# A change to a kernel

A Trainium2 kernel in raw Bass. Each change is traced through the code before it is run; then its result is given, and at the end why.

## The inputs

From the reference program:

~~~python
D_MODEL = 1024
BATCH = 1
SEQ = 512
DEPTH = 2
CHUNK = 64
HEAD_DIM = 64
GROUP_WIDTH = D_MODEL // 4
N_HEADS = GROUP_WIDTH // HEAD_DIM
ROPE_THETA = 10000.0
NEG_INF = -1e30
A_PREV_CHUNKS = 8
REL_CLIP = 128
MLA_NOPE_DIM = HEAD_DIM
MLA_ROPE_DIM = HEAD_DIM // 2
MLA_V_DIM = HEAD_DIM
MLA_Q_RANK = 192
MLA_KV_RANK = 128
Q_BLOCK = 128
SWA_WINDOW = 128
SWA_PREV_CHUNKS = SWA_WINDOW // CHUNK
SWA_KV_HEADS = 2
MEM_LEN = 256
MEM_HEADS = 4
SPLIT_WIDTHS = (
    GROUP_WIDTH, GROUP_WIDTH, GROUP_WIDTH, GROUP_WIDTH,
    MLA_Q_RANK, MLA_KV_RANK, MLA_ROPE_DIM, GROUP_WIDTH,
    GROUP_WIDTH, SWA_KV_HEADS * HEAD_DIM, SWA_KV_HEADS * HEAD_DIM, GROUP_WIDTH,
    GROUP_WIDTH, GROUP_WIDTH,
)
PROJ_WIDTH = sum(SPLIT_WIDTHS)
MIX_WIDTH = D_MODEL
FOURIER_WIDTH = MIX_WIDTH // 2
N_HEADS_2 = (MIX_WIDTH - FOURIER_WIDTH) // HEAD_DIM
N_KV_HEADS = 2
KV_GROUP = N_HEADS_2 // N_KV_HEADS
WINDOW = 128
BLOCK = 128
D_FF = 2816
CONV_WIDTH = 3
EPS = 1e-6
def setup_inputs(seed=0):
    out = dict(first_inputs(seed))
    for name, value in second_inputs(seed + 1).items():
        if name != "x":
            out[name + "_2"] = value
    return out
def setup_inputs(seed=0):
    import zlib
    import numpy as np
    out = dict(_drawn_inputs(seed))
    spreads = {}
    factors = {'rel_bias': 5.623,
     'mla_q_norm': 8.0,
     'w_uq': 2.736,
     'mla_kv_norm': 8.0,
     'swa_sinks': 8.0,
     'norm1_2': 3.302,
     'b_fourier_2': 3.193,
     'q_norm_2': 7.105,
     'k_norm_2': 7.786,
     'sink_2': 8.0,
     'g_fourier_out_2': 6.106,
     'g_attn_out_2': 5.27,
     'norm2_2': 5.481,
     'conv_b_2': 5.363}
    for name, (base, spread) in spreads.items():
        noise = np.random.default_rng([zlib.crc32(name.encode()), seed]).standard_normal(out[name].shape)
        drawn = base * np.exp(spread * noise) if base else spread * noise
        out[name] = __import__('jax').numpy.asarray(drawn.astype(out[name].dtype))
    for name, factor in factors.items():
        out[name] = (out[name] * factor).astype(out[name].dtype)
    return out
~~~

## The kernel

This version passes the check below. Parts that the changes do not touch are left out, as marked.

~~~python
from contextlib import ExitStack
import numpy as np
import concourse.bass as bass
from concourse import mybir
ALU = mybir.AluOpType
ACT = mybir.ActivationFunctionType
AX = mybir.AxisListType
F32 = mybir.dt.float32
F32R = mybir.dt.float32r
I32 = mybir.dt.int32
P = 128
DEPTH = 2
TOK = 512
DM = 1024
KD = DM // P
TT = TOK // P
HD = 64
# ... lines 18 to 22 left out
SLOT = 2 * 2 * 516
FOLDED = 256
SIN_COLS, EDGE_ROW = 2 * SEQF, 2 * SEQF + 2 * FOLDED
FOLD_COLS = 2 * TOK
UP_WIDTH = 2 * KD * P
HALF_SLOT = KD * P
ALPHA = (2.0 * DEPTH) ** 0.25
NEG = -1e30
RING = 4
PIECES = 8
SCALE_B = float((HD + HD // 2) ** -0.5)
B1_CHUNKS = 19
B2_FIRST, B2_CHUNKS = DEPTH * B1_CHUNKS, 12 + 12 + 8 + 10 + 8
def mem_chunk(l, half):
    return 2 * half + 1 if l == 0 else l * B1_CHUNKS + half
def b1_chunk(l, k):
    return 2 * k if l == 0 and k < 2 else l * B1_CHUNKS + 2 + k
def b2_chunk(l, k):
# ... lines 41 to 47 stand in the diff
        if l:
            row = b2_chunk(0, 12) + 12 * (l - 1)
            segs.append((b2_chunk(l, 0), 2, SLOT, "mixed", row, True, 1))
            segs.append((b2_chunk(l, 2), 5, SLOT, "mixed", row + 2, True, PIECES))
            segs.append((b2_chunk(l, 7), 1, SLOT, "mixed", row + 7, "fold", PIECES))
            segs.append((b2_chunk(l, 8), 4, SLOT, "mixed", row + 8, True, PIECES))
        c = b2_chunk(l, 12)
        for n, (f0, nf) in enumerate(HALVES):
            early = 2 if n == 0 else 0
            if early:
                segs.append((c, early, UP_WIDTH, "up", l * FT, True, PIECES))
            segs.append((c + early, nf - early, UP_WIDTH, "up", l * FT + f0 + early, True, 1))
            segs.append((c + nf, KD, nf * P, f"down{n}", l * KD, True, 1))
            c += nf + KD
    return segs
W_IN_TILES = ["aq0", "aq1", "ak0", "ak1", "av0", "av1", "ag0", "ag1", "mq0", "mq1", "mg0", "mg1",
              "bkv", "bq0", "bq1", "ck", "cq0", "cq1", "cv", None, None, None, "cg0", "cg1", "bg0", "bg1"]
AHEAD = 12
# ... lines 66 to 93 left out
def ring_plan():
    plan, uses, at, places = {}, [0] * 8, [0], [0]
    def take(*names, banks=range(RING)):
        for name in names:
            b = banks[at[0] % len(banks)]
            take_on(b, name)
            at[0] += 1
# ... lines 101 to 117 left out
                    take_on(pair_bank(it), ("T", it["n"]))
            for _ in range(units_in_step(block, t)):
                for name in left.pop(0) if left else []:
                    take_on(n % 2, name)
                    n += 1
        assert not left
    for l in range(DEPTH):
        for s in range(2):
            take(*[("w", l, t) for t in W_IN_TILES[2 * s:2 * s + 2]])
            if l == 0:
                take(*[(("mk", "mv")[s], l, t) for t in range(2)])
        take(*[("w", l, t) for t in W_IN_TILES[4:AHEAD]], ("tv", l, "av0"), ("tv", l, "av1"))
        interleave(pairs_block1(l), b1_units(l), 1)
        take(*[("wout", l, t) for t in range(KD)])
        ahead = l + 1 < DEPTH
        take(*[("mk", l + 1, 0)] * ahead, ("mean_bc", l), *[("mk", l + 1, 1), ("mv", l + 1, 0)] * ahead, ("var", l), ("ln_bc", l),
             *[("mv", l + 1, 1)] * ahead)
# ... lines 135 to 142 stand in the diff
        take(("mix_ms", l), ("yf_bc", l), ("ya_bc", l))
        take(*[("wo", l, t) for t in range(KD)])
        for h, (f0, nf) in enumerate(HALVES):
            for f in range(f0, f0 + nf):
                take(("gate", l, f))
                if f == 1:
                    take_on(5, ("inv_bc", 2 * l + 1))
                take(("val", l, f))
                if f == 0:
                    take_on(4, ("ms", 2 * l + 1))
            take(*[("down", l, h, t) for t in range(KD)])
    return plan
def vector_columns():
    cols, at = {}, 0
    def add(name, n):
        nonlocal at
        cols[name] = (at, n)
# ... lines 160 to 190 left out
def build(nc, dram, out):
# ... lines 192 to 194 left out
    with ctx:
# ... lines 196 to 203 left out
        w_hi = place("w_hi", [P, 2, SLOT], F32R)
        w_stage = place("w_stage", [P, 2, SLOT], F32)
        w_lo = place("w_lo", [P, 2, SLOT], F32R)
        xt = place("xt", [P, KD, TOK], F32)
        xh = place("xh", [P, KD, TOK], F32R)
        xl = place("xl", [P, KD, TOK], F32R)
# ... lines 210 to 215 left out
        ones = place("ones", [P, 1], F32)
# ... lines 217 to 271 left out
        def V(name, k=0, n=1, rows=slice(0, P)):
            c0 = vec_cols[name][0] + k
            return vec[rows, c0:c0 + n]
        banks = [ctx.enter_context(nc.psum_tensor(f"ring{i}", [P, 512], F32)) for i in range(RING)]
        s_bank = [ctx.enter_context(nc.psum_tensor(f"scores{i}", [P, 512], F32)) for i in range(2)]
        o_bank = [ctx.enter_context(nc.psum_tensor(f"outs{i}", [P, 512], F32)) for i in range(2)]
        banks += s_bank + o_bank
        sems = {}
        def S(name):
            if name not in sems:
                sems[name] = ctx.enter_context(nc.semaphore(name))
            return sems[name]
        class Chain:
            def __init__(self, eng, name):
                self.eng, self.sem, self.n, self.i, self.per = eng, S(name), 0, None, 0
            def step(self, ins):
                self.n += 1
                ins.then_inc(self.sem, 1)
# ... lines 290 to 333 left out
        def stream_loop(eng, body, written_out=False):
            for c0, n, width, kind, row, by_act, pieces in segments():
                k = 0
                if n == 2 or c0 == 0:
                    for k in range(2):
                        c = c0 + k
                        body(c % 2, lambda a, c=c: c + a, row + k, lambda a, c=c: c // 2 + a, width, kind, c >= 2, by_act, pieces)
                    k = 2
                pairs = 0 if written_out and kind == "mixed" else (n - k) // 2
                if pairs:
                    with eng.Fori(0, pairs) as i:
                        for s in range(2):
                            c = c0 + k + s
                            body(c % 2, lambda a, c=c: i * 2 + (c + a), i * 2 + (row + k + s),
                                 lambda a, c=c: i + (c // 2 + a), width, kind, True, by_act, pieces)
                for r in range(k + 2 * pairs, n):
                    c = c0 + r
                    body(c % 2, lambda a, c=c: c + a, row + r, lambda a, c=c: c // 2 + a, width, kind, True, by_act, pieces)
        @block.sync
        def _(sp):
# ... lines 354 to 357 left out
            def swaps_behind(c):
                for l in range(DEPTH):
                    if c == b1_chunk(l, 10):
# ... lines 361 to 364 left out
                    if c == b1_chunk(l, 11):
# ... lines 366 to 368 left out
                    if c == b1_chunk(l, 13):
# ... lines 370 to 373 left out
                    if c == b2_chunk(l, 3):
# ... lines 375 to 377 left out
                    if c == b2_chunk(l, 4):
# ... lines 379 to 383 left out
            def load(slot, chunk, row, use, width, kind, reuse, by_act, pieces):
                if reuse:
                    sp.wait_ge(S("w_split"), chunk(-1))
                sp.dma_start(w_stage[:, slot, 0:width], dram[kind][row]).then_inc(S(f"w_landed{slot}"), 16)
# ... lines 388 to 391 left out
                if kind == "mixed":
                    swaps_behind(chunk(0))
            def load_constants():
                sp.dma_start(vec[:, :], dram["vec"]).then_inc(S("vec_loaded"), 16)
                sp.dma_start(pos_i[:, :], bass.AP(dram["pos"].tensor, 0, [[0, P], [1, TOK]])).then_inc(S("pos_loaded"), 16)
                for dst, key in ((ident, "ident"), (ones, "ones")):
# ... lines 398 to 403 left out
        def _(pool):
            pool.wait_ge(S("one_row_set"), 1)
            def split(slot, chunk, row, use, width, kind, reuse, by_act, pieces):
                if not by_act:
                    pool.wait_ge(S(f"w_landed{slot}"), use(0) * 16 + 16)
                    if reuse:
                        pool.wait_ge(S("w_used"), chunk(-1))
                    for n in range(pieces):
                        cols = slice(n * width // pieces, (n + 1) * width // pieces)
                        ins = nc.gpsimd.tensor_tensor(w_hi[:, slot, cols], w_stage[:, slot, cols],
                                                      one_row[:, 0:1].to_broadcast([P, width // pieces]), ALU.mult)
                    ins.then_inc(S("w_hi_done"), 1)
                if not reuse and slot == 0:
                    return
                source = w_stage[:, slot, :]
                if by_act == "fold":
                    source, width = w_fold, 2 * FOLD_COLS
                    pool.wait_ge(S(f"w_landed{slot}"), use(0) * 16 + 16)
                    for n in range(pieces):
                        first = n % (pieces // 2) * 2 * FOLD_COLS // pieces
                        cols = slice(first, first + 2 * FOLD_COLS // pieces)
                        mirrored = slice(FOLD_COLS + first, FOLD_COLS + first + 2 * FOLD_COLS // pieces)
                        ins = nc.gpsimd.tensor_tensor(w_fold[:, mirrored if 2 * n >= pieces else cols], w_stage[:, slot, cols],
                                                      w_stage[:, slot, mirrored], ALU.subtract if 2 * n >= pieces else ALU.add)
                    ins.then_inc(S("w_folded"), 1)
# ... lines 429 to 434 stand in the diff
                ins.then_inc(S("w_split"), 1)
            stream_loop(pool, split)
        @block.tensor
        def _(pe):
            used = [False]
            def begin_chunk(c):
                pe.wait_ge(S("w_split"), c + 1)
                used[0] = not isinstance(c, int) or c >= 1
            def mm(o, lhs, rhs, start, stop, last=False):
                ins = nc.tensor.matmul(o, lhs, rhs, start=start, stop=stop, skip_group_check=True)
                if last:
                    ins.then_inc(S("ring_full"), 1)
                elif used[0]:
                    ins.then_inc(S("w_used"), 1)
                    used[0] = False
                return ins
            def r3(o, lh, ll, rh, rl, start, stop, last=False):
                mm(o, ll, rh, start, False)
                mm(o, lh, rl, False, False)
                mm(o, lh, rh, False, stop, last)
            def acquire(name, i=None, per=0):
                v = ring[name][2]
                if v > 0:
                    pe.wait_ge(freed(name), v if i is None else i * per + v)
                return bank(name)
            def wtile(arr, slot, k, t):
                return arr[:, slot, k * 256 + t * P:k * 256 + t * P + P]
            def proj(name, slot, t, i=None, per=0, ready=None, halves=False, midway=None):
                o = acquire(name, i, per)
                for k in range(KD):
                    if halves and k == 0:
                        pe.wait_ge(S("first_split"), 1)
                    if halves and k == KD // 2:
                        pe.wait_ge(S("w_split"), 1)
                    if midway is not None and k == KD // 2:
                        midway()
                    if ready is not None:
                        pe.wait_ge(S("x_split"), ready + k + 1)
                    r3(o[:, :], wtile(w_hi, slot, k, t), wtile(w_lo, slot, k, t), xh[:, k, :], xl[:, k, :],
                       k == 0, k == KD - 1, k == KD - 1)
            def attention(pairs, l, block, between):
                N = len(pairs)
                for t in range(N + 2):
                    if t < N:
# ... lines 479 to 481 left out
                        for it in pairs[t]:
                            nc.tensor.matmul(acquire(("S", it["n"]))[:, 0:it["nb"] * P], q_of(it), k_of(it, l),
                                             start=True, stop=True, skip_group_check=True).then_inc(S("scores_ready"), 1)
                    if t >= 2:
# ... lines 486 to 493 left out
                        for j in range(it["nb"]):
                            for it in pair:
                                lo = 64 * it["par"]
                                ins = nc.tensor.matmul(o_bank[it["o"] % 2][lo:lo + 64, it["qt"] * P:it["qt"] * P + P], v_of(it, l, j),
                                                       probs_t[:, it["par"], j * P:j * P + P], start=(j == 0), stop=(j == it["nb"] - 1),
                                                       skip_group_check=True)
                                if j == it["nb"] - 1:
                                    ins.then_inc(S("pv_done"), 1)
                    if 1 <= t <= N:
                        for it in pairs[t - 1]:
                            pe.wait_ge(S("exp_done"), it["n"] + 1)
                            o = acquire(("T", it["n"]))
                            for j in range(it["nb"]):
                                ins = nc.tensor.transpose(o[:, j * P:j * P + P], probs[:, it["n"] % 3, j * P:j * P + P], ident[:, :])
                            ins.then_inc(S("ring_full"), 1)
# ... lines 509 to 512 left out
            def spread_heads(o):
                pe.wait_ge(S("inv_ready"), o + 1)
                b = acquire(("bc", o))
                for qt in range(TT):
                    for par in range(2):
                        c = 4 * par + qt
                        ins = nc.tensor.matmul(b[64 * par:64 * par + 64, qt * P:qt * P + P], row_inv[:, o % 2, c:c + 1].to_broadcast([P, HD]),
                                               ident[:, :], start=True, stop=True, skip_group_check=True)
                ins.then_inc(S("ring_full"), 1)
# ... lines 522 to 538 left out
            def mean(name, col, tiles, ready, first=True, last=True):
                o = acquire(name) if first else bank(name)
                for k, x in enumerate(tiles):
                    ready(k)
                    rows = x.shape[0]
                    for t in range(TT):
                        ins = nc.tensor.matmul(o[:, col + t:col + t + 1], x[:, t * P:t * P + P], ones[0:rows, 0:1],
                                               start=(first and k == 0 and t == 0), stop=(k == len(tiles) - 1), skip_group_check=True)
                if last:
                    ins.then_inc(S("ring_full"), 1)
            def spread(name, r, col):
                o = acquire(name)
                for t in range(TT):
                    ins = nc.tensor.transpose(o[:, t * P:t * P + P], r[:, col + t:col + t + 1].to_broadcast([P, P]), ident[:, :])
                ins.then_inc(S("ring_full"), 1)
            def after(name, first):
                return lambda k: pe.wait_ge(S(name), first + k + 1)
            def transpose_all(name, source, x):
                wait_taken(pe, source)
                o = acquire(name)
                for j in range(TT):
                    ins = nc.tensor.transpose(o[:, j * P:j * P + P], x[:, j * P:j * P + P], ident[:, :])
                ins.then_inc(S("ring_full"), 1)
            def later_projections(l, c0):
                def tile(name, parts, c, w):
                    o = acquire(("w", l, name))
                    for k in range(KD):
                        if k > 0 and k % (KD // parts) == 0:
                            yield
                        r3(o[:, :], w_hi[:, c % 2, w(k)], w_lo[:, c % 2, w(k)], xh[:, k, :], xl[:, k, :], k == 0, k == KD - 1, k == KD - 1)
                    yield
                def pair_of_tiles(n, parts=4):
                    c = c0 + n
                    begin_chunk(c)
                    for t in range(2):
                        yield from tile(W_IN_TILES[2 * n + t], parts, c, lambda k: slice(k * 256 + t * P, k * 256 + t * P + P))
                for n in range(AHEAD // 2, CHUNK_CQ):
# ... lines 576 to 578 left out
                mean(("lat_ms", l), 0, [tmp[:, 0, :], tmp[0:64, 1, :]], lambda k: None, last=False)
                mean(("lat_ms", l), 4, [tmp[:, 2, :]], lambda k: None, first=False)
                yield
                c = c0 + CHUNK_CQ
                begin_chunk(c)
# ... lines 584 to 589 left out
                c = c0 + CHUNK_CV
                begin_chunk(c)
                yield from tile("cv", 4, c, lambda k: slice(k * P, k * P + P))
                c = c0 + CHUNK_U
                begin_chunk(c)
                pe.wait_ge(S("lat_split"), 3 * l + 3)
                for h in range(4):
                    o = acquire(("uk", l, h))
                    w = slice(768 + h * 64, 768 + h * 64 + 64)
                    r3(o[0:64, :], w_hi[:, c % 2, w], w_lo[:, c % 2, w], lat_h[:, 2, :], lat_l[:, 2, :], True, True, True)
# ... lines 600 to 603 left out
                for t in range(TT):
                    o = acquire(("uv", l, t))
                    w = slice(768 + 256, 768 + 512)
                    r3(o[:, 0:256], lat_h[:, 2, t * P:t * P + P], lat_l[:, 2, t * P:t * P + P], w_hi[:, c % 2, w], w_lo[:, c % 2, w],
# ... lines 608 to 610 left out
                for h in range(4):
                    o = acquire(("uq", l, h))
                    w = slice(h * 96, h * 96 + 96)
                    w1 = slice(384 + h * 96, 384 + h * 96 + 96)
                    r3(o[0:96, :], w_hi[:, c % 2, w], w_lo[:, c % 2, w], lat_h[:, 0, :], lat_l[:, 0, :], True, False)
                    r3(o[0:96, :], w_hi[0:64, c % 2, w1], w_lo[0:64, c % 2, w1], lat_h[0:64, 1, :], lat_l[0:64, 1, :], False, True, True)
# ... lines 617 to 621 left out
            def u_tile(l, c, t, ch, halves=False):
                o = acquire(("u", l, t, ch))
                for k in range(KD):
                    if halves and k == KD // 2:
                        yield
                    r3(o[:, 0:256], xh[:, k, t * P:t * P + P], xl[:, k, t * P:t * P + P],
                       w_hi[:, c % 2, k * 256:k * 256 + 256], w_lo[:, c % 2, k * 256:k * 256 + 256],
                       k == 0, k == KD - 1, k == KD - 1)
            def fourier(l, c0):
                for n in range(2, 2 * TT):
                    if n == TT:
                        begin_chunk(c0 + 4)
                    yield from u_tile(l, c0 + 3 + n // TT, n % TT, n // TT, halves=True)
                    yield
                c = c0 + 5
                begin_chunk(c)
                def table(arr, t, cs):
                    return arr[:, c % 2, t * 2 * SEQF + cs * SEQF:t * 2 * SEQF + cs * SEQF + SEQF]
                def sequence_transform(cs, i, last=True):
                    pe.wait_ge(S("u_split"), 2 * TT * l + TT * (i + 1))
                    o = acquire(("A", l, cs, i))
                    f = slice(FOLDED * cs + i * P, FOLDED * cs + i * P + P)
                    for t in range(TT):
                        r3(o[:, 0:SEQF], u_h[:, t, f], u_l[:, t, f], table(w_hi, t, cs), table(w_lo, t, cs),
# ... lines 646 to 650 left out
                for t in range(TT):
                    r3(o[0:1, 0:SEQF], u_h[:, t, f], u_l[:, t, f], table(w_hi, t, 0), table(w_lo, t, 0), t == 0, t == TT - 1, t == TT - 1)
# ... lines 653 to 656 left out
                c = c0 + 6
                begin_chunk(c)
                for i in range(2):
                    wait_taken(pe, ("A", l, 1, i))
                for i in range(2):
                    o = acquire(("pq", l, i))
                    for k in range(2):
                        w = slice(SIN_COLS + k * FOLDED + i * P, SIN_COLS + k * FOLDED + i * P + P)
                        r3(o[:, 0:SEQF], w_hi[:, c % 2, w], w_lo[:, c % 2, w], a_h[:, 2 + k, :], a_l[:, 2 + k, :], k == 0, k == 1, k == 1)
# ... lines 666 to 668 left out
                for i in range(3):
                    m = P if i < 2 else 1
                    o = acquire(("pq", l, 2 + i))
                    for k in range(2):
                        w = slice(k * SEQF + i * P, k * SEQF + i * P + m)
                        r3(o[0:m, 0:SEQF], w_hi[:, c % 2, w], w_lo[:, c % 2, w], a_h[:, k, :], a_l[:, k, :], k == 0, False)
                    w = slice(EDGE_ROW + i * P, EDGE_ROW + i * P + m)
                    r3(o[0:m, 0:SEQF], w_hi[0:1, c % 2, w], w_lo[0:1, c % 2, w], a_h[0:1, 2, :], a_l[0:1, 2, :], False, True, True)
                    yield
                c = c0 + 7
                begin_chunk(c)
                for n in range(5):
                    wait_taken(pe, ("pq", l, n))
                for ot in range(4):
                    o = acquire(("yP", l, ot))
                    for k in range(2):
                        w = slice(k * TOK + ot * P, k * TOK + ot * P + P)
                        r3(o[:, 0:SEQF], w_hi[:, c % 2, w], w_lo[:, c % 2, w], pq_h[:, 2 + k, :], pq_l[:, 2 + k, :], k == 0, False)
                    w = slice(FOLD_COLS + ot * P, FOLD_COLS + ot * P + P)
                    r3(o[:, 0:SEQF], w_hi[0:1, c % 2, w], w_lo[0:1, c % 2, w], pq_h[0:1, 4, :], pq_l[0:1, 4, :], False, True, True)
                    yield
                    o = acquire(("yQ", l, ot))
                    for k in range(2):
                        w = slice(FOLD_COLS + k * TOK + ot * P, FOLD_COLS + k * TOK + ot * P + P)
                        r3(o[:, 0:SEQF], w_hi[:, c % 2, w], w_lo[:, c % 2, w], pq_h[:, k, :], pq_l[:, k, :], k == 0, k == 1, k == 1)
                    yield
            def memory(l, half, t):
                c = mem_chunk(l, half)
                if t == 0:
                    begin_chunk(c)
                    pe.wait_ge(S("mem_split"), KD * (l + 1))
                o = acquire((("mk", "mv")[half], l, t))
                for k in range(KD):
                    if half == 0:
                        r3(o[:, 0:MEM], wtile(w_hi, c % 2, k, t), wtile(w_lo, c % 2, k, t), mem_h[:, k, :], mem_l[:, k, :],
                           k == 0, k == KD - 1, k == KD - 1)
                    else:
                        r3(o[:, 0:MEM], mem_h[:, k, t * P:t * P + P], mem_l[:, k, t * P:t * P + P],
                           w_hi[:, c % 2, k * 256:k * 256 + 256], w_lo[:, c % 2, k * 256:k * 256 + 256],
                           k == 0, k == KD - 1, k == KD - 1)
            for l in range(DEPTH):
                for s in range(2):
                    c = b1_chunk(l, s)
                    if c > 0:
                        begin_chunk(c)
                    for t in range(2):
                        proj(("w", l, W_IN_TILES[2 * s + t]), c % 2, t, ready=KD * l if s + t == 0 else None, halves=c + t == 0)
# ... lines 716 to 718 left out
                c0 = b1_chunk(l, 2) - 2
                with pe.Fori(0, AHEAD // 4 - 1) as i:
                    for s in range(2, 4):
                        begin_chunk(i * 2 + (c0 + s))
                        for t in range(2):
                            proj(("w", l, W_IN_TILES[2 * s + t]), (c0 + s) % 2, t, i, 1)
                pe.wait_ge(S("const_loaded"), 16 * 4)
                for t in range(2):
                    transpose_all(("tv", l, f"av{t}"), ("w", l, f"av{t}"), qb[:, t, :])
                attention(PAIRS[l], l, 1, later_projections(l, c0))
                c = c0 + 13
                with pe.Fori(0, 2) as i:
                    for s in range(2):
                        begin_chunk(i * 2 + (c + s))
                        for t in range(2):
                            o = acquire(("wout", l, 2 * s + t), i, 1)
                            for n, k in enumerate(OUT_ORDER):
                                if s + t == 0:
                                    pe.wait_ge(S("mix_split"), KD * l + n + 1)
                                r3(o[:, :], wtile(w_hi, (c + s) % 2, k, t), wtile(w_lo, (c + s) % 2, k, t), xh[:, k, :], xl[:, k, :],
                                   n == 0, n == KD - 1, n == KD - 1)
                ahead = l + 1 < DEPTH
                if ahead:
# ... lines 742 to 748 stand in the diff
                if ahead:
                    memory(l + 1, 0, 1)
                    memory(l + 1, 1, 0)
                mean(("var", l), 0, [g[:, k, :] for k in range(0, KD, 2)], after("centred_sum", KD // 2 * l))
                pe.wait_ge(S("ln_inv"), l + 1)
                spread(("ln_bc", l), rtok, 0)
                if ahead:
                    memory(l + 1, 1, 1)
            for l in range(DEPTH):
                c0 = b2_chunk(l, 0)
# ... lines 759 to 771 stand in the diff
                proj(("v", l), c % 2, 1)
                o = acquire(("hms", l))
                pe.wait_ge(S("head_sq"), 5 * (l + 1))
                pe.wait_ge(S("tables_loaded"), 48)
                for t in (0, 1, 2, 3, 4):
                    g0 = 32 * (t % 4)
                    ins = nc.tensor.matmul(o[g0:g0 + 32, :], head_ones[:, 2:34] if t < 4 else head_ones[:, 0:32], head_sq(t),
                                           start=(t < 4), stop=(t > 0), skip_group_check=True)
                ins.then_inc(S("ring_full"), 1)
                wait_taken(pe, ("v", l))
                o = acquire(("tv2", l))
                for j in range(TT):
                    ins = nc.tensor.transpose(o[:, j * P:j * P + P], tmp[:, 3, j * P:j * P + P], ident[:, :])
                ins.then_inc(S("ring_full"), 1)
                def head_columns():
                    wait_taken(pe, ("hms", l))
                    o = acquire(("hmt", l))
                    for j in range(TT):
                        ins = nc.tensor.transpose(o[:, j * P:j * P + P], probs[:, 0, j * P:j * P + P], ident[:, :])
                    ins.then_inc(S("ring_full"), 1)
                begin_chunk(c0 + 3)
                for _ in u_tile(l, c0 + 3, 0, 0):
                    pass
                head_columns()
                for _ in u_tile(l, c0 + 3, 1, 0):
                    pass
                pe.wait_ge(S("head_inv"), l + 1)
                o = acquire(("k_bc", l))
                for j in range(TT):
                    for h in range(2):
                        ins = nc.tensor.matmul(o[h * HD:h * HD + HD, j * P:j * P + P], head_inv[:, 4, j, h:h + 1].to_broadcast([P, HD]),
                                               ident[:, :], start=True, stop=True, skip_group_check=True)
                ins.then_inc(S("ring_full"), 1)
                attention(PAIRS[DEPTH + l], l, 2, fourier(l, c0))
                mean(("mix_ms", l), 0, y_squares[0:1], after("y_sum", 3 * l + 2), last=False)
                mean(("mix_ms", l), 4, ya_squares[0:1], after("ya_sum", 3 * l + 2), first=False)
# ... lines 808 to 810 left out
                c = c0 + 8
                with pe.Fori(0, 2) as i:
                    for s in range(2):
                        begin_chunk(i * 2 + (c + s))
                        for t in range(2):
                            name = ("wo", l, 2 * s + t)
                            o = acquire(name, i, 1)
                            for k in range(KD):
                                if s + t == 0:
                                    pe.wait_ge(S("mix_split"), KD * (DEPTH + l) + k + 1)
                                r3(o[:, :], wtile(w_hi, (c + s) % 2, k, t), wtile(w_lo, (c + s) % 2, k, t), mix_h[:, k, :], mix_l[:, k, :],
                                   k == 0, k == KD - 1, k == KD - 1)
                c = c0 + 12
                for h, (f0, nf) in enumerate(HALVES):
                    first = 0
                    if h == 0:
                        first = 2
                        begin_chunk(c)
                        proj(("gate", l, 0), c % 2, 0, ready=KD * (DEPTH + 2 * l + 1))
                        proj(("val", l, 0), c % 2, 1)
                        mean(("ms", 2 * l + 1), 0, [g[:, 0, :]], after("sq_sum", (KD - 1) * (2 * l + 2) - 1))
                        begin_chunk(c + 1)
                        proj(("gate", l, 1), (c + 1) % 2, 0)
                        pe.wait_ge(S("norm_inv"), 2 * l + 2)
                        spread(("inv_bc", 2 * l + 1), rtok, 0)
                        proj(("val", l, 1), (c + 1) % 2, 1)
                    with pe.Fori(0, (nf - first) // 2) as i:
                        for s in range(2):
                            f = f0 + first + s
                            begin_chunk(i * 2 + (c + first + s))
                            proj(("gate", l, f), (c + first + s) % 2, 0, i, 1)
                            proj(("val", l, f), (c + first + s) % 2, 1, i, 1)
                    c += nf
                    pe.wait_ge(S("act_split"), FT * l + f0 + nf - 2)
                    with pe.Fori(0, 2) as i:
                        for s in range(4):
                            begin_chunk(i * 4 + (c + s))
                            o = acquire(("down", l, h, s), i, 1)
                            for k in range(nf):
# ... lines 850 to 852 left out
                                r3(o[:, :], w_hi[:, (c + s) % 2, w], w_lo[:, (c + s) % 2, w], act_h[:, k, :], act_l[:, k, :],
# ... lines 854 to 856 left out
        def _(act):
            A = nc.scalar.activation
# ... lines 859 to 865 left out
            def round_chunk(c, width=SLOT, half=None, folded=None):
                first, last = (0, width) if half is None else (half * width // 2, (half + 1) * width // 2)
                source = w_stage[:, c % 2, :] if folded is None else w_fold
                if half != 1:
                    if folded is None:
                        act.wait_ge(S(f"w_landed{c % 2}"), c // 2 * 16 + 16)
                    else:
                        act.wait_ge(S("w_folded"), folded + 1)
                    if c >= 2:
                        act.wait_ge(S("w_used"), c - 1)
                ins = A(w_hi[:, c % 2, first:last], source[:, first:last], ACT.Copy)
                if half != 0:
                    ins.then_inc(S("w_hi_done"), 1)
            for k in range(KD):
                act.wait_ge(S(f"x_loaded{k // 2}"), 16)
                A(xh[:, k, :], xt[:, k, :], ACT.Copy).then_inc(S("x_hi"), 1)
                if k == 1:
                    act.wait_ge(S("w_landed0"), 16)
                    A(w_hi[:, 0, 0:HALF_SLOT], w_stage[:, 0, 0:HALF_SLOT], ACT.Copy).then_inc(S("first_hi"), 1)
                if k == 3:
                    A(w_hi[:, 0, HALF_SLOT:SLOT], w_stage[:, 0, HALF_SLOT:SLOT], ACT.Copy).then_inc(S("w_hi_done"), 1)
            round_chunk(1)
# ... lines 888 to 926 left out
            def split_out(l, n):
                k = OUT_ORDER[n]
                act.wait_ge(S("out_taken"), 8 * l + n + 1)
                A(xh[:, k, :], g[:, k, :], ACT.Copy).then_inc(S("mix_hi"), 1)
# ... lines 931 to 933 left out
            for l in range(DEPTH):
# ... lines 935 to 938 left out
                round_chunk(b1_chunk(l, 0) + 2)
                if l == 0:
                    for t in range(2):
                        take_memory(l, 0, t)
                    round_chunk(mem_chunk(0, 0) + 2)
                for t in range(2):
                    evac(w(f"ak{t}"), ka[:, t, :])
                round_chunk(b1_chunk(l, 1) + 2)
                if l == 0:
                    for t in range(2):
                        take_memory(l, 1, t)
                    round_chunk(mem_chunk(0, 1) + 2)
                for t in range(2):
                    evac(w(f"av{t}"), qb[:, t, :])
                round_chunk(b1_chunk(l, 2) + 2)
# ... lines 954 to 959 left out
                round_chunk(b1_chunk(l, 3) + 2)
                for t in range(2):
                    evac(w(f"mq{t}"), qm[:, t, :], scale=0.125)
                round_chunk(b1_chunk(l, 4) + 2)
# ... lines 964 to 970 left out
                def later_projections():
# ... lines 972 to 976 left out
                    def round_halves(n, c):
                        for half in range(2):
                            yield from until(n + half)
                            round_chunk(c, half=half)
                    for n, k, name, rows, sq_rows in ((3, 2, "bkv", P, P), (7, 0, "bq0", P, P), (11, 1, "bq1", 96, 64)):
                        if name != "bq0":
                            yield from round_halves(n - 3, b1_chunk(l, 7 if name == "bkv" else 8))
# ... lines 984 to 990 left out
                    round_chunk(b1_chunk(l, 9), half=0)
# ... lines 992 to 995 left out
                    round_chunk(b1_chunk(l, 9), half=1)
# ... lines 997 to 1006 left out
                    round_chunk(b1_chunk(l, 10), half=0)
                    yield from until(27)
                    round_chunk(b1_chunk(l, 10), half=1)
                    yield from until(29)
                    evac(w("cv"), qb[:, 2, :])
                    for n in range(2):
                        yield from until(30 + n)
                        round_chunk(b1_chunk(l, 11), half=n)
# ... lines 1015 to 1026 left out
                    yield from round_halves(38, b1_chunk(l, 12))
# ... lines 1028 to 1033 left out
                    yield from round_halves(46, b1_chunk(l, 13))
# ... lines 1035 to 1039 left out
                        split_out(l, n)
                attention(PAIRS[l], l, 1, lambda it: None, lambda it: split_out(l, 7) if it["o"] % 8 == 7 else None, later_projections())
                ahead = l + 1 < DEPTH
                if ahead:
                    load(mem_f[:, :, :], dram["mem"], "mem_loaded")
                    load_bias(l + 1)
                round_chunk(b1_chunk(l, 14))
                round_chunk(b1_chunk(l, 15))
                if ahead:
                    split_memory(l + 1)
                round_chunk(b1_chunk(l, 16))
                if ahead:
                    for half in range(2):
                        round_chunk(mem_chunk(l + 1, half))
                    take_memory(l + 1, 0, 0)
                else:
                    act.wait_ge(S("rope_done"), 11 * DEPTH)
# ... lines 1057 to 1062 stand in the diff
                if ahead:
                    take_memory(l + 1, 0, 1)
                    round_chunk(b1_chunk(l + 1, 0))
                    take_memory(l + 1, 1, 0)
                evac(("var", l), stat[:, 4:8], ACT.Sqrt, cols=slice(0, 4), bias=V("eps5"))
                for k in range(KD):
                    act.wait_ge(S("ln_scaled"), KD * l + k + 1)
                    chain.step(A(xt[:, k, :], xt[:, k, :], ACT.Identity, bias=V(("lnb", l), k)))
                    if l + 1 < DEPTH:
                        A(xh[:, k, :], xt[:, k, :], ACT.Copy).then_inc(S("x_hi"), 1)
                    else:
                        A(xh[:, k, :], xt[:, k, :], ACT.Copy, scale=V(("g1", 0), k)).then_inc(S("x_hi"), 1)
                if ahead:
                    take_memory(l + 1, 1, 1)
                    round_chunk(b1_chunk(l + 1, 1))
                else:
                    for k in range(KD):
                        A(g[:, k, :], xt[:, k, :], ACT.Square).then_inc(S("norm_sq"), 1)
            for l in range(DEPTH):
# ... lines 1082 to 1084 left out
                norm_std(("ms", 2 * l))
                for t in range(5):
# ... lines 1087 to 1089 left out
                    if t in (1, 3):
                        round_chunk(b2_chunk(l, 2 + t // 2))
# ... lines 1092 to 1109 left out
                round_chunk(b2_chunk(l, 4))
                def fourier():
                    for n in range(2, 2 * TT):
                        if n == 2:
                            u_hi(0)
                        if n in (4, 5):
                            round_chunk(b2_chunk(l, 5), half=n - 4)
# ... lines 1117 to 1122 left out
                    round_chunk(b2_chunk(l, 6))
# ... lines 1124 to 1129 left out
                    for n in range(5):
# ... lines 1131 to 1133 left out
                        if n < 2:
                            round_chunk(b2_chunk(l, 7), 2 * FOLD_COLS, half=n, folded=l)
# ... lines 1136 to 1139 left out
                    for ot in range(4):
# ... lines 1141 to 1143 left out
                        if ot == 0:
                            round_chunk(b2_chunk(l, 8), half=0)
                        yield
                        if ot == 0:
                            round_chunk(b2_chunk(l, 8), half=1)
# ... lines 1149 to 1164 left out
                round_chunk(b2_chunk(l, 9))
                def prepare_norm(names, gain, gl, k):
                    wait_taken(act, names(k))
                    A(g[:, k, :], xt[:, k, :], ACT.Square).then_inc(S("norm_sq"), 1)
                    A(xh[:, k, :], xt[:, k, :], ACT.Copy, scale=V((gain, gl), k)).then_inc(S("x_hi"), 1)
                for k in range(KD):
                    prepare_norm(lambda k: ("wo", l, k), "g2", l, k)
                    if k in (1, 3, 5):
                        round_chunk(b2_chunk(l, 10 + k // 2), SLOT if k < 5 else UP_WIDTH)
                round_chunk(b2_chunk(l, 13), UP_WIDTH)
                norm_std(("ms", 2 * l + 1))
                round_chunk(b2_chunk(l, 14), UP_WIDTH)
                def round_weights(i, c, width):
                    act.wait_ge(S(f"w_landed{c % 2}"), i * 16 + (c // 2 * 16 + 16))
                    act.wait_ge(S("w_used"), i * 2 + (c - 1))
                    A(w_hi[:, c % 2, 0:width], w_stage[:, c % 2, 0:width], ACT.Copy).then_inc(S("w_hi_done"), 1)
                c0 = b2_chunk(l, 12)
                for h, (f0, nf) in enumerate(HALVES):
                    def glu(i, first, width):
                        for s in range(2):
                            f = FT * l + f0 + first + s
                            taps = i * 2 + (f0 + first + s)
                            for v, kind in enumerate(("gate", "val")):
                                act.wait_ge(S("normed"), i * 4 + (2 * f + v + 1))
                                A(g[:, 4 * s + 2 + v, :], bank((kind, l, f0 + first + s))[:, :], ACT.Identity, bias=convw[:, l, taps, 4 * v + 3:4 * v + 4],
                                  scale=convw[:, l, taps, 4 * v + 1:4 * v + 2]).then_inc(S("tap_done"), 1)
                            if first > 0 or s > 0 or h > 0:
                                round_weights(i, c0 + first + s + 2, width)
# ... lines 1193 to 1203 left out
                    c0 += nf
                    if h == 0:
                        with act.Fori(0, 3) as i:
                            for s in range(2):
                                round_weights(i, c0 + 2 + s, nf * P)
                        c0 += KD
                        for s in range(2):
                            round_weights(0, c0 + s, UP_WIDTH)
                for k in range(KD):
                    if k + 2 < KD:
                        round_weights(0, c0 + 2 + k, nf * P)
                    if l + 1 < DEPTH:
                        if k + 2 == KD:
                            round_chunk(b2_chunk(l + 1, 0))
                        prepare_norm(lambda k: ("down", l, 1, k), "g1", l + 1, k)
                        if k + 1 == KD:
                            round_chunk(b2_chunk(l + 1, 1))
# ... lines 1221 to 1225 left out
        def _(dve):
# ... lines 1227 to 1237 left out
            for k in range(KD):
                dve.wait_ge(S("x_hi"), k + 1)
                v.tensor_tensor(xl[:, k, :], xt[:, k, :], xh[:, k, :].bitcast(F32), ALU.subtract).then_inc(S("x_split"), 1)
                if k == 1:
                    dve.wait_ge(S("first_hi"), 1)
                    v.tensor_tensor(w_lo[:, 0, 0:HALF_SLOT], w_stage[:, 0, 0:HALF_SLOT], w_hi[:, 0, 0:HALF_SLOT].bitcast(F32),
                                    ALU.subtract).then_inc(S("first_split"), 1)
                if k == 3:
                    dve.wait_ge(S("w_hi_done"), 1)
                    dve.wait_ge(S("first_split"), 1)
                    v.tensor_tensor(w_lo[:, 0, HALF_SLOT:SLOT], w_stage[:, 0, HALF_SLOT:SLOT], w_hi[:, 0, HALF_SLOT:SLOT].bitcast(F32),
# ... lines 1249 to 1341 left out
            def out_lo(l, n):
                k = OUT_ORDER[n]
                dve.wait_ge(S("mix_hi"), 8 * l + n + 1)
                v.tensor_tensor(xl[:, k, :], g[:, k, :], xh[:, k, :].bitcast(F32), ALU.subtract).then_inc(S("mix_split"), 1)
            def square_sum(n, k):
                dve.wait_ge(S("norm_sq"), KD * n + k + 1)
                if k >= 2:
                    dve.wait_ge(S("sq_sum"), (KD - 1) * n + k - 1)
                v.tensor_tensor(g[:, 0, :], g[:, 0, :], g[:, k, :], ALU.add).then_inc(S("sq_sum"), 1)
            x_stage = [1]
            def x_lo(k, gain=None):
                dve.wait_ge(S("x_hi"), KD * x_stage[0] + k + 1)
                if gain is None:
                    ins = v.tensor_tensor(xl[:, k, :], xt[:, k, :], xh[:, k, :].bitcast(F32), ALU.subtract)
                else:
                    ins = v.scalar_tensor_tensor(out=xl[:, k, :], in0=xt[:, k, :], scalar=V(gain, k), in1=xh[:, k, :].bitcast(F32),
                                                 op0=ALU.mult, op1=ALU.subtract)
                ins.then_inc(S("x_split"), 1)
                if k == KD - 1:
                    x_stage[0] += 1
            for l in range(DEPTH):
# ... lines 1363 to 1452 left out
                for k in range(KD):
                    wait_taken(dve, ("wout", l, k))
                    v.tensor_tensor(xt[:, k, :], xt[:, k, :], bank(("mean_bc", l))[:, :], ALU.subtract).then_inc(S("centred"), 1)
# ... lines 1456 to 1458 left out
                dve.wait_ge(S("centred"), KD * (l + 1))
# ... lines 1460 to 1475 left out
            for l in range(DEPTH):
                def norm_inv(n):
                    wait_taken(dve, ("ms", n))
# ... lines 1479 to 1523 left out
                step(v.tensor_tensor(head_inv[:, 0:4, :, :], cells[:, :, :, 0:2],
                                     rtok[:, 4:8].unsqueeze(1).unsqueeze(3).to_broadcast([P, 4, TT, 2]), ALU.mult))
                v.tensor_tensor(head_inv[:, 4, :, :], cells[:, 0, :, 2:4], rtok[:, 4:8].unsqueeze(2).to_broadcast([P, TT, 2]),
# ... lines 1527 to 1536 left out
                def u_fold(n):
                    name, t = ("u", l, n % TT, n // TT), n % TT
                    dve.wait_ge(S("u_side"), 2 * TT * l + n + 1)
                    for part, op in ((1, ALU.add), (2, ALU.subtract)):
                        ins = v.scalar_tensor_tensor(out=eo[:, n % 2, part, :], in0=bank(name)[:, 0:P], scalar=rtok[:, t:t + 1],
                                                     in1=eo[:, n % 2, 0, :], op0=ALU.mult, op1=op)
                    ins.then_inc(freed(name), 1)
# ... lines 1544 to 1618 left out
                for h, (f0, nf) in enumerate(HALVES):
                    def glu(i, first):
                        for s in range(2):
                            f = FT * l + f0 + first + s
                            for kind, c in (("gate", 0), ("val", 1)):
                                name = (kind, l, f0 + first + s)
                                wait_full(dve, name, i, 4)
                                v.tensor_tensor(bank(name)[:, :], bank(name)[:, :], tmp[:, 0, :], ALU.mult).then_inc(S("normed"), 1)
                            for kind, c in (("gate", 0), ("val", 1)):
                                name = (kind, l, f0 + first + s)
# ... lines 1629 to 1667 left out
def layouts(i):
# ... lines 1669 to 1671 left out
    mixed = []
    mem_kv = lambda l, half: padded(tiles_of(x["w_mem_kv"][l][:, half * 256:half * 256 + 256]))
    c_order = [0, 2, 1, 3]
    for l in range(DEPTH):
# ... lines 1676 to 1688 left out
        if l:
            mixed += [mem_kv(l, 0), mem_kv(l, 1)]
        for k in range(CHUNK_BG + 1):
            if k == CHUNK_CV:
                mixed.append(padded(tiles_of(cols["cv"])))
# ... lines 1694 to 1797 left out
~~~

## The check

Each version is built for the chip and then run in the instruction-level simulator with its race detector on. The run must end, and the outputs must be finite and agree with the reference within bounds. A version can fail by a data race, a semaphore race, a deadlock, NaN or inf, wrong values, a read of memory that it has not written, or a refusal by the build. The simulator fills memory that was never written with NaN and refuses most reads of bytes that still belong to an earlier tile. The race detector takes semaphore waits and drains, with what follows from them, as order. Queue order serves between TensorE's matmuls and transposes, except in the row-tile case below; on another engine it does not order a compute instruction's write after an earlier compute instruction's read, whatever the distance. It also counts as data races, when nothing orders them, two engines on one PSUM bank and 32-partition quadrant, reads included; two matmuls from different row tiles of one tiling mode into one bank and quadrant; and two Pool instructions in which different Q7 cores both read or both write the same 16 partitions, the cores being counted from each operand's start partition. A wait on an engine's compute instruction covers its earlier compute instructions. Most reads of SBUF or PSUM bytes last written under another tensor's name are refused, padding included.

## Change 1, to the kernel above

~~~diff
--- before.py
+++ after.py
@@ -41,7 +41,7 @@
     return B2_FIRST + l * B2_CHUNKS + k
 def segments():
     marks = [(0, True, 1), (b1_chunk(0, AHEAD // 2), True, PIECES), (b1_chunk(1, 0), True, 1),
-             (b1_chunk(1, AHEAD // 2), True, PIECES), (b2_chunk(0, 0), False, PIECES), (b2_chunk(0, 2), True, PIECES),
+             (b1_chunk(1, AHEAD // 2), True, PIECES), (b2_chunk(0, 0), False, PIECES), (b2_chunk(0, 1), True, PIECES), (b2_chunk(0, 2), True, PIECES),
              (b2_chunk(0, 7), "fold", PIECES), (b2_chunk(0, 8), True, PIECES), (b2_chunk(0, 12), None, 0)]
     segs = [(c, end - c, SLOT, "mixed", c, by_act, pieces) for (c, by_act, pieces), (end, _, _) in zip(marks, marks[1:])]
     for l in range(DEPTH):
@@ -135,8 +135,12 @@
     for l in range(DEPTH):
         take(("q", l, 0), ("q", l, 1))
         take_on(4, ("ms", 2 * l))
+        if l == 0:
+            take(("q", l, 2))
         take_on(5, ("inv_bc", 2 * l))
-        take(("q", l, 2), ("q", l, 3), ("k", l), ("v", l))
+        if l:
+            take(("q", l, 2))
+        take(("q", l, 3), ("k", l), ("v", l))
         for b, name in ((3, ("hms", l)), (2, ("tv2", l)), (0, ("u", l, 0, 0)), (5, ("hmt", l)), (1, ("u", l, 1, 0)), (4, ("k_bc", l))):
             take_on(b, name)
         interleave(pairs_block2(l), fourier_units(l), 2)
@@ -429,6 +433,8 @@
                 pool.wait_ge(S("w_hi_done"), chunk(1))
                 if not reuse:
                     pool.wait_ge(S("w_split"), 1)
+                if kind == "mixed" and isinstance(row, int) and row == b2_chunk(0, 1):
+                    pool.wait_ge(S("centred"), KD * DEPTH)
                 for n in range(pieces):
                     cols = slice(n * width // pieces, (n + 1) * width // pieces)
                     ins = nc.gpsimd.tensor_tensor(w_lo[:, slot, cols], source[:, cols], w_hi[:, slot, cols].bitcast(F32), ALU.subtract)
@@ -742,7 +748,9 @@
                     memory(l + 1, 0, 0)
                 o = acquire(("mean_bc", l))
                 pe.wait_ge(S("res_sum"), (KD - 2) * (l + 1))
-                nc.tensor.matmul(o[:, :], ones[:, 0:1].to_broadcast([P, P]), g[:, 0, :], start=True, stop=False, skip_group_check=True)
+                ins = nc.tensor.matmul(o[:, :], ones[:, 0:1].to_broadcast([P, P]), g[:, 0, :], start=True, stop=False, skip_group_check=True)
+                if not ahead:
+                    ins.then_inc(S("w_used"), 1)
                 wait_taken(pe, ("wout", l, KD - 1))
                 nc.tensor.matmul(o[:, :], ones[:, 0:1].to_broadcast([P, P]), xt[:, KD - 1, :], start=False, stop=True,
                                  skip_group_check=True).then_inc(S("ring_full"), 1)
@@ -759,13 +767,24 @@
                 def spread_norm():
                     pe.wait_ge(S("norm_inv"), 2 * l + 1)
                     spread(("inv_bc", 2 * l), rtok, 0)
-                for t in range(4):
-                    c = c0 + t // 2
-                    if t % 2 == 0:
-                        begin_chunk(c)
-                    proj(("q", l, t), c % 2, t % 2, ready=KD * (DEPTH + 2 * l) if t == 0 else None, midway=spread_norm if t == 2 else None)
-                    if t == 1:
-                        mean(("ms", 2 * l), 0, [g[:, 0, :]], after("sq_sum", (KD - 1) * (2 * l + 1) - 1))
+                def mean_square():
+                    mean(("ms", 2 * l), 0, [g[:, 0, :]], after("sq_sum", (KD - 1) * (2 * l + 1) - 1))
+                begin_chunk(c0)
+                if l == 0:
+                    used[0] = False
+                    o = [acquire(("q", l, t)) for t in range(2)]
+                    for k in range(KD):
+                        pe.wait_ge(S("x_split"), KD * DEPTH + k + 1)
+                        for t in range(2):
+                            r3(o[t][:, :], wtile(w_hi, c0 % 2, k, t), wtile(w_lo, c0 % 2, k, t), xh[:, k, :], xl[:, k, :],
+                               k == 0, k == KD - 1, k == KD - 1)
+                else:
+                    for t in range(2):
+                        proj(("q", l, t), c0 % 2, t, ready=KD * (DEPTH + 2 * l) if t == 0 else None)
+                    mean_square()
+                begin_chunk(c0 + 1)
+                proj(("q", l, 2), (c0 + 1) % 2, 0, midway=mean_square if l == 0 else spread_norm)
+                proj(("q", l, 3), (c0 + 1) % 2, 1, midway=spread_norm if l == 0 else None)
                 c = c0 + 2
                 begin_chunk(c)
                 proj(("k", l), c % 2, 0)
@@ -1057,6 +1076,8 @@
                     load(cos64[:, :], dram["cos_w"], "tables_loaded")
                     load(sin64[:, :], dram["sin_w"], "tables_loaded")
                     load(head_ones[:, :], dram["head_ones"], "tables_loaded")
+                if not ahead:
+                    round_chunk(b2_chunk(0, 1))
                 for k in range(KD):
                     act.wait_ge(S("centred"), KD * l + k + 1)
                     A(g[:, k, :], xt[:, k, :], ACT.Square).then_inc(S("centred_sq"), 1)
~~~

### Trace

1. The hunks, in order.
   - `segments()`: the mark for chunks 38 and 39 (`by_act` False) is split. Chunk 38 stays False and chunk 39 becomes True with PIECES. Touches `w_hi`/`w_lo` slots 0 and 1, `w_hi_done`, `w_used`.
   - `ring_plan()`: for l = 0, `("q",0,2)` is taken before `("inv_bc",0)`.
   - Pool `split`: a new wait `centred >= KD * DEPTH` before the low part of row 39.
   - PE `mean_bc`: for the last layer, its first matmul increments `w_used`.
   - PE q projections: for l = 0, q0 and q1 are interleaved over k, `used[0] = False` on chunk 38, and `mean_square` and `spread_norm` move into q2 and q3.
   - Act: a new `round_chunk(b2_chunk(0, 1))` in the last layer, before the centred squares.

2. Chunk numbers. `B2_FIRST` = 2·19 = 38, so `b2_chunk(0,0)` = 38 (slot 0), `b2_chunk(0,1)` = 39 (slot 1) and `b2_chunk(0,2)` = 40. The last output-projection chunks of layer 1 start at `b1_chunk(1,2) - 2 + 13` = 34 and end at 37 (slot 1). Each one-chunk segment gives `n = 1`, so `k = 0`, `pairs = 0`, and the tail loop runs the body once with the integer rows 38 and 39. The test `row == b2_chunk(0, 1)` is met only by 39: other mixed segments have rows equal to their chunks, and those of l = 1 start at 50. Fori rows are excluded by `isinstance`. Exactly one Act call covers chunk 39, and Pool no longer rounds it. This closes.

3. Does the `w_used` count still agree? The first matmul of each chunk c >= 1 raises it to c. Chunk 37 gives 37, `mean_bc` of l = 1 gives 38, chunk 38 gives nothing because `used[0] = False` follows its `begin_chunk`, and chunk 39 gives 39. Act's chunk 40 needs `c - 1` = 39. For l = 0, `ahead` is true and `mean_bc` adds nothing. The totals agree.

4. Is slot 1 free when Act writes chunk 39 there? `round_chunk(39)` waits `w_landed1 >= 19*16+16` = 320 and `w_used >= 38`. The latter is now the `mean_bc` matmul, behind all chunk 37 matmuls on TensorE. The Trainium skill on TensorE states that matmuls start and complete in program order, so chunk 37 has been read. The load of 39 waits `w_split >= 38`, so stage slot 1 is free too. Pool's low write follows Act through `w_hi_done >= 40`, provided that count means what it says.

5. Does it? `w_hi_done` now gets the increment of chunk 38 from Pool and that of chunk 39 from Act. Value before both: 38, since Pool waited for `w_hi_done >= 38` in splitting chunk 37. Pool for chunk 38 waits `w_landed0` and `w_used >= 37`, issues eight `tensor_tensor` pieces, the last with `ins.then_inc(S("w_hi_done"), 1)`, and then runs `pool.wait_ge(S("w_hi_done"), chunk(1))`, that is >= 39. Act's increment comes from `ins.then_inc(S("w_hi_done"), 1)` in `round_chunk(39)`. The question is whether anything places Act's increment after Pool's wait.

6. Act's predecessors, one at a time.
   - `w_landed1 >= 320`: that load waits `w_split >= 38`, which is chunk 37 finished. It says nothing about chunk 38.
   - `w_used >= 38`: the `mean_bc` matmul. It follows chunk 37's matmuls, the acquisition of its bank, and `res_sum >= 12`. PE reaches `begin_chunk(38)`, the first wait on `w_split >= 39`, only later. The printed DVE lines wait on `w_hi_done` only at the start, and Pool's printed stream is `split` alone.
   - `rope_done >= 22` and the table loads stand before it. Some lines around them are left out, but no printed one ties them to chunk 38.

   Before the change `w_used >= 38` meant chunk 38's first matmul, hence `w_split >= 39`, hence Pool's wait passed. The new increment took that chain away.

7. The consequence with values. From 38, if Act completes first, the count becomes 39 and Pool's wait for >= 39 passes while its own last high piece may be in flight. Then `w_lo` of slot 0 subtracts a `w_hi` not known to be written. The Trainium skill on GPSIMD says that completion gates whatever waits on the semaphore and does not hold back the next Pool instruction, so program order is no substitute. Usually Pool would finish first, because it starts at chunk 37's first matmul, but timing is not order for the detector. Either increment can meet the wait. The new `centred >= 16` wait sits after `wait_ge(w_hi_done, 40)` in chunk 39, so it comes too late to order anything for chunk 38.

8. Could Pool's other chunk waits be affected? For chunk 39 the wait is >= 40 and needs both increments, so it is sound. Chunk 40 waits `w_used >= 39`, which comes from chunk 39's first matmul after `w_split >= 40`. The overlap is confined to chunks 38 and 39.

9. Is there a deadlock? Act stops at `round_chunk(39)` until the `mean_bc` matmul, which needs `res_sum` and a bank, both from work in front. Pool's `centred >= 16` needs DVE after `mean_bc`, and PE up to there needs no chunk 39. No cycle shows.

10. The q order. For l = 0 the `ring_full` increments come as q0, q1, ms, q2, inv_bc, q3: `mean_square` ends midway through q2 and `spread_norm` midway through q3. The plan takes q0, q1, ms, q2, inv_bc, q3. For l = 1 both orders are q0, q1, ms, inv_bc, q2, q3. q0 and q1 lie in separate ring banks, so interleaving the groups clears no bits of the other; ms and inv_bc lie in banks 4 and 5. Values are unchanged.

11. Weighing. Slot reuse, counts and ring order hold. The fault met first is Pool's wait `w_hi_done >= 39` for chunk 38, which Act's unordered increment for chunk 39 can also satisfy. A possible data race on `w_hi` slot 0 follows from the same cause but ranks behind it. The forecast is a semaphore race.

Verdict before the run: it fails with a semaphore race (chance of passing: 13 in 100).

### Result

The version failed with a semaphore race.

~~~text
SemaphoreRace: Activation (I-8746) increments semaphore 123:w_hi_done from 39 to 40 and is not ordered after Pool (I-699)'s wait for it >= 39, which can be met by Pool (I-697) (incremented it to 39) and also by this update: on hardware the wait may pass after either.
~~~

## Trying a fix

Steps 5 to 7 found this fault: Activation I-8746 is chunk 39's increment from 39 to 40, Pool I-697 is chunk 38's own, Pool I-699 the wait for 39. One repair is to order I-8746 after I-697; a wait in front of Activation's new call does so.

~~~diff
--- before.py
+++ after.py
@@ -1078,4 +1078,5 @@
                     load(head_ones[:, :], dram["head_ones"], "tables_loaded")
                 if not ahead:
+                    act.wait_ge(S("w_hi_done"), b2_chunk(0, 1))
                     round_chunk(b2_chunk(0, 1))
                 for k in range(KD):
~~~

Before Activation rounds chunk 39, `w_hi_done` can reach 39 only through Pool's chunk 38 increment, so Activation's increment now follows the one that Pool's wait counts. Pool's high part needs only `w_used >= 37` and its load, so no cycle appears. The counts stay as they were. The remaining risk is a fault in the reordered q projections or in left-out lines, which the first message may have hidden; it weighs less than the cure. Chance of passing: 85 in 100.

The patched version passed the check.

The run confirms that the added wait cures the fault in the simulator; the patched version was not run on a chip. It gives up the overlap of Activation's chunk 39 rounding with Pool's high pieces of chunk 38, and keeps every hunk of the change. The forecast's "needs only `w_used >= 37` and its load" is too narrow: Pool must first pass chunk 37's `pool.wait_ge(S("w_hi_done"), chunk(1))`, a wait for 38.

## Why change 1 failed

The rule that decides the case is the check's: an increment that could also meet a wait for at least a count, in place of one that the wait counted, is safe only when it is ordered after the wait or after the increments that the wait counted.

In the kernel before, both chunks were Pool's. Act's next increment, for chunk 40, waits `w_used >= 39`, raised by chunk 39's first matmul after `w_split >= 40`, so after Pool's wait.

Chip harm is unclear. If the wait did pass early, Pool would read its own fresh `w_hi`; the Trainium skill's GPSIMD Engine Reference describes stale reads of partitions another core wrote, and here each core reads what it wrote itself.

The trace in hindsight. Steps 5 and 6 decided it, and their counts hold, as do 320, 22 and 16. Step 7 goes beyond its source where it says "program order is no substitute" on the skill's authority: that page's hazard concerns partitions a different core wrote, while these operands share start partitions. The "possible data race" of step 11 is unproven; no run shows it. Step 6 left some lines unseen, and the message confirms its reading. The patched version keeps the q order, the `mean_bc` increment and both one-chunk segments. Its run bears out steps 3 and 10 in the simulator. Row 39 is still an integer there, so the `centred` wait is issued, and the run ended: what step 9 says of Act's and Pool's waits holds in the simulator too, with one more wait on Act than step 9 weighed.

To carry over. When a chunk's rounding moves to another engine while a neighbouring chunk's stays, check that the new increment of the shared counting semaphore is ordered after every wait for the lower value, or after the increments which that wait counts; an early stand-in increment of `w_used` can remove that order.
